# A change to a kernel

A Trainium2 kernel in raw Bass. Each change is traced through the code before it is run; then its result is given, and at the end why.

## The inputs

From the reference program:

~~~python
D_MODEL = 1024
BATCH = 1
SEQ = 1024
DEPTH = 1
DEC_BATCH = 8
DEC_SEQ = 8
PAST_LEN = 8192
PAGE_SIZE = 128
D_MIX = D_MODEL
W_A = D_MIX // 2
W_B = D_MIX - W_A
H_A = 8
H_B = 8
HD_B = W_B // H_B
D_IN = 2 * W_A + 2 * W_B
D_FF = 4 * D_MODEL
CONV_A_WIDTH = 31
CONV_B_WIDTH = 4
RG_C = 8.0
EPS = 1e-6
kernel_name = "hymba_conformer_rglru_adaln_decoder_step"
_drawn_inputs = setup_inputs
def setup_inputs(seed: int = 0) -> dict:
    key = jax.random.key(seed)
    ks = jax.random.split(key, 40)
    f32 = jnp.float32
    def nrm(k, shape, scale):
        return jax.random.normal(k, shape, f32) * scale
    u = jax.random.uniform(ks[0], (DEPTH, W_B), f32, 0.9, 0.999)
    a_base = u ** (1.0 / RG_C)
    lru_lambda = jnp.log(a_base) - jnp.log1p(-a_base)
    return {
        "x_prompt": nrm(ks[1], (BATCH, SEQ, D_MODEL), 1.0),
        "x_sample": nrm(ks[2], (DEC_BATCH, DEC_SEQ, D_MODEL), 1.0),
        "c_prompt": nrm(ks[3], (BATCH, D_MODEL), 1.0),
        "c_sample": nrm(ks[4], (DEC_BATCH, D_MODEL), 1.0),
        "state_conv_a": nrm(ks[5], (DEPTH, DEC_BATCH, CONV_A_WIDTH - 1, W_A), 1.0),
        "state_conv_b": nrm(ks[6], (DEPTH, DEC_BATCH, CONV_B_WIDTH - 1, W_B), 1.0),
        "state_lru_h": nrm(ks[7], (DEPTH, DEC_BATCH, W_B), 0.5),
        "w_ada": nrm(ks[8], (DEPTH, D_MODEL, 6 * D_MODEL), D_MODEL ** -0.5),
        "b_ada": nrm(ks[9], (DEPTH, 6 * D_MODEL), 0.02),
        "g_mix": 1.0 + nrm(ks[10], (DEPTH, D_MODEL), 0.02),
        "w_in": nrm(ks[11], (DEPTH, D_MODEL, D_IN), D_MODEL ** -0.5),
        "b_in": nrm(ks[12], (DEPTH, D_IN), 0.02),
        "conv_a_w": nrm(ks[13], (DEPTH, CONV_A_WIDTH, W_A), CONV_A_WIDTH ** -0.5),
        "conv_a_b": nrm(ks[14], (DEPTH, W_A), 0.02),
        "ln_a_g": 1.0 + nrm(ks[15], (DEPTH, W_A), 0.02),
        "ln_a_b": nrm(ks[16], (DEPTH, W_A), 0.02),
        "conv_b_w": nrm(ks[17], (DEPTH, CONV_B_WIDTH, W_B), CONV_B_WIDTH ** -0.5),
        "conv_b_b": nrm(ks[18], (DEPTH, W_B), 0.02),
        "w_gate_a": nrm(ks[19], (DEPTH, H_B, HD_B, HD_B), HD_B ** -0.5),
        "b_gate_a": nrm(ks[20], (DEPTH, W_B), 0.02),
        "w_gate_x": nrm(ks[21], (DEPTH, H_B, HD_B, HD_B), HD_B ** -0.5),
        "b_gate_x": nrm(ks[22], (DEPTH, W_B), 0.02),
        "lru_lambda": lru_lambda,
        "w_out": nrm(ks[23], (DEPTH, D_MIX, D_MODEL), D_MIX ** -0.5),
        "g_ffn": 1.0 + nrm(ks[24], (DEPTH, D_MODEL), 0.02),
        "w_up": nrm(ks[25], (DEPTH, D_MODEL, D_FF), D_MODEL ** -0.5),
        "w_down": nrm(ks[26], (DEPTH, D_FF, D_MODEL), D_FF ** -0.5),
        "g_final": 1.0 + nrm(ks[27], (D_MODEL,), 0.02),
    }
def setup_inputs(seed=0):
    import zlib
    import numpy as np
    out = dict(_drawn_inputs(seed))
    spreads = {}
    factors = {'g_mix': 2.956,
     'conv_a_b': 8.0,
     'ln_a_g': 22.406,
     'ln_a_b': 23.601,
     'b_gate_a': 8.0,
     'b_gate_x': 8.0,
     'g_ffn': 3.649,
     'g_final': 9.787}
    for name, (base, spread) in spreads.items():
        noise = np.random.default_rng([zlib.crc32(name.encode()), seed]).standard_normal(out[name].shape)
        drawn = base * np.exp(spread * noise) if base else spread * noise
        out[name] = __import__('jax').numpy.asarray(drawn.astype(out[name].dtype))
    for name, factor in factors.items():
        out[name] = (out[name] * factor).astype(out[name].dtype)
    return out
~~~

## The kernel

This version passes the check below. Parts that the changes do not touch are left out, as marked.

~~~python
from contextlib import ExitStack
import concourse.bass as bass
from concourse import mybir
F32 = mybir.dt.float32
F32R = mybir.dt.float32r
ALU = mybir.AluOpType
ACT = mybir.ActivationFunctionType
AX = mybir.AxisListType
P = 128
D = 1024
KD = D // P
SEQ = 1024
NB, TB = 8, 8
SMP = NB * TB
TOK = SEQ + SMP
NT = SEQ // P + 1
WA = 512
J = WA // P
KA, KB = 31, 4
# ... lines 20 to 23 left out
NC = 3
CW = [CH, CH, TOK - 2 * CH]
PROMPT2 = SEQ - 2 * CH
GA_P = KA - 1 + SEQ
GA_S = KA - 1 + TB
GA_W = GA_P + NB * GA_S
RB_P = KB - 1 + SEQ
RB_S = KB - 1 + TB
RB_W = RB_P + NB * RB_S
STEPS_A = KA + 2
EPS = 1e-6
N_ROWS_PAR = 15
C_BIN, C_BADA, C_GMIX, C_GFFN, C_CAB, C_LNG, C_LNB, C_CBB, C_BGA, C_BGX, C_LAM, C_CBW = (
    0, 16, 64, 72, 80, 84, 88, 92, 96, 100, 104, 108)
N_PAR = C_CBW + KB * J
M_SHM, M_SCM, M_GTM, M_SHF, M_SCF, M_GTF = (8 * i for i in range(6))
# ... lines 40 to 46 stand in the diff
def trunk(nc, x_prompt, x_sample, c_prompt, c_sample, state_conv_a, state_conv_b, state_lru_h,
          w_ada, b_ada, g_mix, w_in, b_in, conv_a_w, conv_a_b, ln_a_g, ln_a_b, conv_b_w, conv_b_b,
          w_gate_a, b_gate_a, w_gate_x, b_gate_x, lru_lambda, w_out, g_ffn, w_up, w_down, g_final,
          y_prompt, y_sample, ca_prompt, cb_prompt, h_prompt, ca_sample, cb_sample, h_sample):
    ctx = ExitStack()
    with ctx:
# ... lines 53 to 65 left out
        def sem(name):
            return ctx.enter_context(nc.semaphore(name))
        ident = sb("ident", [P, P])
        mean_w = sb("mean_w", [P, P])
        par = sb("par", [P, N_PAR])
# ... lines 71 to 74 left out
        pick = sb("pick", [P, 9])
# ... lines 76 to 79 left out
        hb = sb("hb", [P, 2, J])
        k4 = sb("k4", [P, 2, J])
        sp = sb("sp", [P, 5, J])
# ... lines 83 to 85 left out
        raw = sb("raw", [P, 2, D])
# ... lines 87 to 91 left out
        w_hi = sb("w_hi", [P, 2, D], F32R)
        w_lo = sb("w_lo", [P, 2, D], F32R)
        stk = sb("stk", [P, KD, P], F32R)
        rx = shared([("conv_a_below", [P, J, TOK], F32), ("smp_prod", [P, 2, SMP, KA], F32)],
                    [("conv_a", [P, J, TOK], F32), ("gel", [P, J, TOK], F32)],
                    [("x2", [P, NT, D], F32)])
        conv_a, smp_prod, gel, x2 = rx["conv_a"], rx["smp_prod"], rx["gel"], rx["x2"]
        rh = shared([("ada0", [P, ADA0, KD, GW], F32)],
                    [("act_hi", [P, KD, TOK], F32R), ("act_lo", [P, KD, TOK], F32R)])
        ada0, act_hi, act_lo = rh["ada0"], rh["act_hi"], rh["act_lo"]
        rw = shared([("ld_sa", [120, 2, WA], F32), ("ld_c", [9, 2, D], F32),
                     ("ld_par", [P, 3, P], F32), ("ld_sb", [NB * (KB - 1), WA], F32)],
# ... lines 104 to 109 stand in the diff
        lru, ga, rec, sg, wb_hi, wb_lo = (rw[n] for n in ("lru", "ga", "rec", "sg", "wb_hi", "wb_lo"))
# ... lines 111 to 116 stand in the diff
        rt = shared([("sq", [P, J, CH], F32)], [("relu", [P, 2, CH], F32), ("relu2", [P, 2, CH], F32)],
                    [("stage", [P, 4, WA], F32)], [("raw_ada", [P, 2, 2 * GW], F32)], [("xn", [P, 2, D], F32)])
        raw_ada = rt["raw_ada"]
        sq, relu, relu2, stage, xn = rt["sq"], rt["relu"], rt["relu2"], rt["stage"], rt["xn"]
        ps = ctx.enter_context(nc.psum_tensor("ps", [P, 8, 512], F32))
        c_in, par_in, sa_in, wg_in = (sem(n) for n in ("c_in", "par_in", "sa_in", "wg_in"))
        x_in = [sem(f"x_in{t}") for t in range(NT)]
        ada0_in = [[sem(f"ada0_in{g}_{h}") for h in range(2)] for g in range(ADA0)]
        raw_in = [sem("raw_in0"), sem("raw_in1")]
        gf_in, stored = sem("gf_in"), sem("stored")
        ada_in = [sem("ada_in0"), sem("ada_in1")]
        staged_out = sem("staged_out")
        pool_set = sem("pool_set")
        pool_ord = sem("pool_ord")
# ... lines 131 to 137 stand in the diff
        std_done, xn_done = sem("std_done"), sem("xn_done")
        tr_done, hf_d, hf_a = sem("tr_done"), sem("hf_d"), sem("hf_a")
        nhi_done, nlo_done = sem("nhi_done"), sem("nlo_done")
        nlo_even, nlo_odd = sem("nlo_even"), sem("nlo_odd")
        sc_done = sem("sc_done")
        hi_ready, lo_ready = sem("hi_ready"), sem("lo_ready")
        strip_a, strip_b = sem("strip_a"), sem("strip_b")
        evac_a, evac_b = sem("evac_a"), sem("evac_b")
        ga_ready, conva_tap, convb_tap = sem("ga_ready"), sem("conva_tap"), sem("convb_tap")
        smp_ready, smp_sum = sem("smp_ready"), sem("smp_sum")
        gated, tails = sem("gated"), sem("tails")
        st_tr, st_cp = sem("st_tr"), sem("st_cp")
        gate_a, gate_x = sem("gate_a"), sem("gate_x")
        a_done, th_done, q_done, m_done, h_done, yb_done = (
            sem(n) for n in ("a_done", "th_done", "q_done", "m_done", "h_done", "yb_done"))
        k_done = sem("k_done")
        mean_done, xc_done, sq_done, var_done, sd_done, xs_done, sig_done, ya_done = (
            sem(n) for n in ("mean_done", "xc_done", "sq_done", "var_done", "sd_done", "xs_done",
# ... lines 156 to 173 left out
        rows = [P] * (NT - 1) + [SMP]
        a_t = [lru[:, j, :] for j in range(J)]
        m_t = [rec[:, j, 0:TOK] for j in range(J)]
        def wait(eng, s, value):
            if not isinstance(value, int) or value > 0:
                eng.wait_ge(s, value)
        def wait_apart(eng, s, value):
            eng.wait_ge(pool_set, 1)
            eng.wait_ge(s, value)
# ... lines 183 to 188 stand in the diff
        def _(sp):
            def load_x(t):
                src = x_prompt[0, t * P:(t + 1) * P, :] if t < NT - 1 else xs_rows
                sp.dma_start(x2[0:rows[t], t, :], src).then_inc(x_in[t], 16)
            def load_piece(n_ge, slot, src, view):
                wait(sp, lo_ready, n_ge)
                dst = raw_k[:, slot, :, :] if view else raw[:, slot, :]
                sp.dma_start(dst, src).then_inc(raw_in[slot], 16)
            def load_ada(m, i):
                wait(sp, ada_lo, 4 * m + i - 1)
                sp.dma_start(raw_ada[:, i % 2, :].rearrange("p (k n) -> p k n", n=GW),
                             wada_v[:, 2 * i:2 * i + 2, bass.ds(m * GW + ADA0 * GW, GW)]).then_inc(ada_in[i % 2], 16)
            sp.wait_ge(c_in, 32)
            for g in range(ADA0):
                for h in range(2):
                    sp.dma_start(ada0[:, g, 4 * h:4 * h + 4, :],
                                 wada_v[:, 4 * h:4 * h + 4, g * GW:(g + 1) * GW]).then_inc(ada0_in[g][h], 16)
# ... lines 206 to 215 left out
            def step(m, nxt, apart=WA):
                if nxt is not None:
                    for s in range(2):
                        load_piece(2 * m + s + 1, s, win_v[:, :, bass.ds(nxt + s * apart, P)], True)
                load_ada(m, 2)
                load_ada(m, 3)
                if nxt is not None:
                    load_ada(m + 1, 0)
                    load_ada(m + 1, 1)
# ... lines 225 to 263 left out
        def _(pool):
# ... lines 265 to 307 left out
            def step(m, glu, first, last):
                if not last:
                    strip_lo(2 * m + 2, 0, strip_a, NC * (m + 1))
                split_ada(4 * m + 2, 0)
                split_ada(4 * m + 3, 1)
                if glu and first:
                    product(m)
                    pool.wait_ge(sa_cp, 2)
                    pool.wait_ge(tr_done, NT)
                if not last:
                    strip_lo(2 * m + 3, 1, strip_b, NC * (m + 1))
                    split_ada(4 * m + 4, 0)
                if glu and not first:
                    product(m)
                if not last:
                    split_ada(4 * m + 5, 1)
                if glu:
                    sample_taps(m, m % 2)
# ... lines 326 to 373 left out
        def _(act):
            ordered = [0]
            def own(ins):
                ordered[0] += 1
                ins.then_inc(act_ord, 1)
                act.wait_ge(act_ord, ordered[0])
# ... lines 380 to 401 left out
            def norm(n, t, src, junk, wait_free):
                wait_free()
                r = rows[t]
                own(act.activation(junk[0:r, 0:D], src[0:r, t, :], ACT.Square, accum_out=ssq[0:r, 0, t:t + 1]))
                act.activation(ssq[0:r, 1, t:t + 1], ssq[0:r, 0, t:t + 1], ACT.Sqrt, scale=1.0 / D,
                               bias=eps[0:r, :]).then_inc(std_done, 1)
# ... lines 408 to 423 left out
            def strip_hi(n, slot, used, count):
                wait(act, used, count)
                hi(n, slot, w_hi[:, slot, :], 16 * (n // 2 + 1))
            def group_rows(g, bank):
                act.activation(ada_rows[:, :], ps[:, bank, :], ACT.Copy).then_inc(rows_out, 1)
            def group_out(g, bank, col):
                act.wait_ge(ada_tr, g + 1)
                for i in range(4):
                    last = act.activation(mod[:, bass.ds(4 * g + i, 1), :], ps[:, bank, col + 9 * i:col + 9 * i + 9].unsqueeze(1),
                                          ACT.Identity, bias=par[:, bass.ds(C_BADA + i + 4 * g, 1)])
                last.then_inc(ada_evac, 1)
            def ada_split(m, i):
                q, slot = 4 * m + i, i % 2
                wait_apart(act, ada_in[slot], 16 * (2 * m + i // 2 + 1))
                wait(act, ada_used, q - 1)
                act.activation(aw_hi[:, slot, :], raw_ada[:, slot, :],
                               ACT.Copy).then_inc(ada_hi, 1)
# ... lines 441 to 477 stand in the diff
                else:
                    act.activation(dst_p(c * CH, PROMPT2), ps[:, src_bank, 0:PROMPT2], func, bias=bias)
                    act.activation(dst_s, ps[:, src_bank, PROMPT2:PROMPT2 + SMP].rearrange("p (b t) -> p b t", t=TB),
                                   func, bias=bias).then_inc(done, 1)
            def value_out(c, bank, j):
                chunk_out(c, bank, lambda o, w: ga[:, j, KA - 1 + o:KA - 1 + o + w], ga_s[:, j, :, KA - 1:GA_S],
                          ACT.Identity, par[:, bass.ds(C_BIN + j, 1)], evac_a)
            def gate_out(c, bank, j):
                chunk_out(c, bank, lambda o, w: sg[:, o:o + w], sg[:, SEQ:TOK].rearrange("p (b t) -> p b t", t=TB),
                          ACT.Sigmoid, par[:, bass.ds(C_BIN + J + j, 1)], evac_b)
# ... lines 488 to 490 left out
            def gelu_out(c, bank, j, done):
                chunk_out(c, bank, lambda o, w: gel[:, j, o:o + w],
                          gel[:, j, SEQ:TOK].rearrange("p (b t) -> p b t", t=TB), ACT.Gelu_apprx_tanh,
                          par[:, bass.ds(C_BIN + 3 * J + j, 1)], done)
            def step(m, first, last, out_a, out_b):
                if not first:
                    wait_apart(act, ada_used, 4 * m)
                    group_rows(m + ADA0 - 1, 6)
                for c in range(NC):
                    if c == 2 and not first:
# ... lines 501 to 507 stand in the diff
                ada_split(m, 2)
                ada_split(m, 3)
                for c in range(NC):
                    wait_apart(act, strip_b, NC * m + c + 1)
                    out_b(c, (c + 1) % 2)
                if not last:
                    act.wait_ge(raw_in[1], 16 * (m + 2))
                    act.activation(w_hi[:, 1, :], raw[:, 1, :], ACT.Copy).then_inc(hi_ready, 1)
# ... lines 516 to 527 stand in the diff
            def gelu_step(q, last):
                def out_a(c, bank):
                    if q == 0 and c == 0:
                        act.wait_ge(smp_sum, J)
# ... lines 532 to 540 stand in the diff
            gelu_step(1, True)
            act.wait_ge(ada_used, 4 * 2 * J)
            group_rows(ADA_G - 1, 6)
            act.wait_ge(ada_tr, ADA_G)
            group_out(ADA_G - 1, 7, 0)
            act.wait_ge(k_done, 3 + 8)
            act.wait_ge(strip_b, NC * 2 * J)
            act.wait_ge(ada_used, 4 * 2 * J)
# ... lines 549 to 656 left out
            def mlp(b, last):
                n = W_MLP0 + 2 + 8 * b
                half = W_MLP0 // 2 + 1 + 4 * b
                def down(i, at, slot):
                    hi(n, slot, wb_hi[:, i, :], 16 * (half + at // 2 + 1))
                def strip(at, slot, count):
                    wait(act, up_done, count)
                    hi(n, slot, w_hi[:, slot, :], 16 * (half + at // 2 + 1))
# ... lines 665 to 705 left out
        def _(dve):
            ordered = [0]
            def own(ins):
                ordered[0] += 1
                ins.then_inc(dve_ord, 1)
                dve.wait_ge(dve_ord, ordered[0])
# ... lines 712 to 741 left out
            def modulate(n, t, scale, shift0, slot, free, lo_sem, slot_lo=None, free_lo=0):
# ... lines 743 to 747 left out
                if t < NT - 1:
# ... lines 749 to 751 left out
                    last.then_inc(hf_d, 1)
                    if lo_sem is not None:
                        dve.wait_ge(hf_a, hfa(n))
                else:
                    hs = hf[:, :, 0:SMP].rearrange("p k (b t) -> p k b t", t=TB)
                    src = ps[:, b:b + 2, :].rearrange("p a (k c) -> p (a k) c", c=P)[:, :, 0:SMP].rearrange(
# ... lines 758 to 762 left out
                    for k in range(KD):
                        last = dve.tensor_tensor(hs[:, k], hs[:, k],
                                                 mod[:, shift0 + k, 1:9].unsqueeze(2).broadcast_to([P, NB, TB]), ALU.add)
                    last.then_inc(hf_d, 1)
                if lo_sem is not None:
                    dve.wait_ge(nhi_done, n + 1)
# ... lines 769 to 798 stand in the diff
                    w = taps(k)
                    win, win_s = src[:, j, k:k + SEQ], src_s[:, j, :, k:k + TB]
                    if k == 0:
                        bias = par[:, bass.ds(bias_col + j, 1)]
                        dve.tensor_scalar(out[:, j, 0:SEQ], win, w, bias, ALU.mult, ALU.add).then_inc(done, 1)
                        dve.tensor_scalar(out_s, win_s, w, bias, ALU.mult, ALU.add).then_inc(done, 1)
                    else:
                        dve.wait_ge(done, 2 * width * j + 2 * k - 1 + base)
                        dve.scalar_tensor_tensor(out=out[:, j, 0:SEQ], in0=win, scalar=w, in1=out[:, j, 0:SEQ],
                                                 op0=ALU.mult, op1=ALU.add).then_inc(done, 1)
                        dve.wait_ge(done, 2 * width * j + 2 * k + base)
                        dve.scalar_tensor_tensor(out=out_s, in0=win_s, scalar=w, in1=out_s,
                                                 op0=ALU.mult, op1=ALU.add).then_inc(done, 1)
            acc = [ps[:, 2 + 2 * n:4 + 2 * n, :].rearrange("p a b -> p (a b)") for n in range(2)]
            def conv_a_tile(j):
                out, out_s, bias = conv_a[:, j, 0:SEQ], conv_a[:, j, SEQ:TOK], par[:, bass.ds(C_CAB + j, 1)]
                for k in range(KA):
                    w, win, a = caw[:, bass.ds(j + k * J, 1)], ga[:, j, k:k + SEQ], acc[k % 2]
                    if k == 0:
                        dve.tensor_scalar(a, win, w, bias, ALU.mult, ALU.add).then_inc(conva_tap, 1)
                    elif k == 1:
                        dve.tensor_scalar(a, win, w, None, ALU.mult).then_inc(conva_tap, 1)
                    else:
                        if k == KA // 4:
                            dve.wait_ge(smp_ready, j + 1)
                            dve.tensor_reduce(out_s, smp_prod[:, j % 2, :, :], AX.X, ALU.add).then_inc(smp_sum, 1)
                        dve.wait_ge(conva_tap, STEPS_A * j + k - 1)
                        dve.scalar_tensor_tensor(out=out if k == KA - 1 else a, in0=win, scalar=w, in1=a,
                                                 op0=ALU.mult, op1=ALU.add).then_inc(conva_tap, 1)
                dve.wait_ge(conva_tap, STEPS_A * j + KA)
                dve.tensor_tensor(out, out, acc[1], ALU.add).then_inc(conva_tap, 1)
                dve.wait_ge(smp_sum, j + 1)
# ... lines 831 to 839 stand in the diff
                    dve.wait_ge(out, NC * (J + 1) + NC * q)
                    j = 2 * q + s
                    conv(rec, rec_s, KB, lambda k: par[:, bass.ds(C_CBW + j + k * J, 1)], cb, j, convb_tap, C_CBB, 0)
            def over_tiles(ap, w):
                return ap.unsqueeze(1).broadcast_to([P, J, w])
            for c in range(NC):
                t0, w = c * CH, CW[c]
                dve.wait_ge(mean_done, c + 1)
                dve.tensor_tensor(conv_a[:, :, t0:t0 + w], conv_a[:, :, t0:t0 + w], over_tiles(ps[:, 2 + c, 0:w], w),
                                  ALU.subtract).then_inc(xc_done, 1)
# ... lines 850 to 889 left out
            def ya_lo(c):
# ... lines 891 to 893 left out
                ins = dve.tensor_tensor(act_lo[:, 0:J, t0:t0 + n], conv_a[:, :, t0:t0 + n],
                                        act_hi[:, 0:J, t0:t0 + n].bitcast(F32), ALU.subtract)
                if c == 2:
                    ins = dve.tensor_tensor(stk[:, 0:J, SMP:P], conv_a[:, :, SEQ:TOK],
# ... lines 898 to 925 left out
            def add_tile(t, bank, first):
                src = ps[:, bank:bank + 2, :].rearrange("p a b -> p (a b)")
# ... lines 928 to 951 left out
            def squares(b):
                for q in range(12):
# ... lines 954 to 961 left out
                    ins = dve.tensor_tensor(wb_lo[:, FI + i, cols], f[:, 0:n], wb_hi[:, FI + i, cols].bitcast(F32),
                                            ALU.subtract)
                    if c == 2:
                        ins = dve.tensor_tensor(stk[:, i, SMP:P], f[:, PROMPT2:CW[c]], stk[:, i, 0:SMP].bitcast(F32),
# ... lines 966 to 980 left out
            def final(t):
# ... lines 982 to 984 left out
                dve.scalar_tensor_tensor(out=x2[0:r, t, :], in0=x2[0:r, t, :], scalar=ssq[0:r, 2, t:t + 1],
                                         in1=raw[0:r, 0, :], op0=ALU.mult, op1=ALU.mult).then_inc(fin_y, 1)
# ... lines 987 to 991 left out
        def _(pe):
            mm = nc.tensor.matmul
            pe.wait_ge(pool_set, 1)
            pe.wait_ge(c_in, 32)
            for k in range(KD):
                last = nc.tensor.transpose(ps[:, 0, 9 * k:9 * k + 9], ld_c[0:9, 0, k * P:(k + 1) * P], ident[0:9, 0:9])
            last.then_inc(c_tr, 1)
            def ada_plain(g):
                for h in range(2):
                    pe.wait_ge(ada0_in[g][h], 16)
# ... lines 1002 to 1009 stand in the diff
            nc.tensor.transpose(ps[:, 1, 256:288], ld_par[0:32, 2, :], ident[0:32, 0:32])
            for j in range(J):
                last = nc.tensor.transpose(ps[:, 1, 288 + 24 * j:312 + 24 * j], ld_sb[:, j * P:(j + 1) * P],
                                           ident[0:24, 0:24])
            last.then_inc(par_tr, 1)
            pe.wait_ge(sa_in, 32)
            for h in range(2):
                for j in range(J):
# ... lines 1018 to 1060 stand in the diff
                    xh, xl = act_hi[:, k, c * CH:c * CH + CW[c]], act_lo[:, k, c * CH:c * CH + CW[c]]
                    out = ps[:, bank, 0:CW[c]]
                    mm(out, wh, xh, start=(k == 0), stop=False)
                    mm(out, wh, xl, start=False, stop=False)
                    last = mm(out, wl, xh, start=False, stop=(k == KD - 1))
                last.then_inc(done, 1)
            def mean(c, bank, src, done):
                for j in range(J):
                    last = mm(ps[:, bank, 0:CW[c]], mean_w[:, :], src(j), start=(j == 0), stop=(j == J - 1))
                last.then_inc(done, 1)
            def mean_a(c):
                if c == 0:
                    pe.wait_ge(conva_tap, STEPS_A * J)
                mean(c, 2 + c, lambda j: conv_a[:, j, c * CH:c * CH + CW[c]], mean_done)
            def var_a(c):
# ... lines 1076 to 1124 stand in the diff
            for j in range(J):
                pe.wait_ge(convb_tap, 2 * KB * (j + 1))
                for g, done, out in ((0, gate_a, evac_a), (1, gate_x, evac_b)):
                    for c in range(NC):
                        if j > 0:
                            pe.wait_ge(out, NC * (2 * J + j) - 2 + c)
                        mm(ps[:, 3 * g + c, 0:CW[c]], wg[:, g, j, :], cb[:, j, c * CH:c * CH + CW[c]],
                           start=True, stop=True).then_inc(done, 1)
            def turn_state(n, bank, r, src):
                wait(pe, st_cp, n - 1)
# ... lines 1135 to 1206 left out
            def mlp(b, first):
                n = W_MLP0 + 8 * b
                for i in range(FI):
                    at = (0, 1, 4, 7)[i]
# ... lines 1211 to 1245 left out
def hfa(n):
    return n + 1 - (n >= NT - 1) - (n >= 2 * NT - 1)
# ... lines 1248 to 1268 left out
~~~

## The check

Each version is built for the chip and then run in the instruction-level simulator with its race detector on. The run must end, and the outputs must be finite and agree with the reference within bounds. A version can fail by a data race, a semaphore race, a deadlock, NaN or inf, wrong values, a read of memory that it has not written, or a refusal by the build. The simulator fills memory that was never written with NaN and refuses most reads of bytes that still belong to an earlier tile. The race detector takes semaphore waits and drains, with what follows from them, as order. Queue order serves between TensorE's matmuls and transposes, except in the row-tile case below; on another engine it does not order a compute instruction's write after an earlier compute instruction's read, whatever the distance. It also counts as data races, when nothing orders them, two engines on one PSUM bank and 32-partition quadrant, reads included; two matmuls from different row tiles of one tiling mode into one bank and quadrant; and two Pool instructions in which different Q7 cores both read or both write the same 16 partitions, the cores being counted from each operand's start partition. A wait on an engine's compute instruction covers its earlier compute instructions. Most reads of SBUF or PSUM bytes last written under another tensor's name are refused, padding included.

## Change 1, to the kernel above

~~~diff
--- before.py
+++ after.py
@@ -40,7 +40,7 @@
 GW = 512
 ADA0 = 4
 ADA_G = 6 * D // GW
-AHEAD = 4
+ADA_PLAIN = 2
 C_LO = 32
 W_OUT0 = 16
 W_MLP0 = W_OUT0 + KD
@@ -104,6 +104,7 @@
                     [("lru", [P, J, TOK], F32), ("ga", [P, J, GA_W], F32), ("rec", [P, J, RB_W], F32),
                      ("sg", [P, TOK], F32), ("ada_rows", [P, GW], F32),
                      ("tail_p", [P, J, KA - 1], F32)],
+                    [("above_h", [P, J, TOK], F32), ("ada_h", [P, J, GA_W], F32R), ("ada_l", [P, J, RB_W], F32R)],
                     [("aw_hi", [P, 2, D], F32R), ("aw_lo", [P, 2, D], F32R)],
                     [("wb_hi", [P, KD, D], F32R), ("wb_lo", [P, KD, D], F32R)])
         ld_sa, ld_c, ld_par, ld_sb = (rw[n] for n in ("ld_sa", "ld_c", "ld_par", "ld_sb"))
@@ -111,6 +112,7 @@
         tail_p = rw["tail_p"]
         cb = ga[:, :, 0:TOK]
         ada_rows, aw_hi, aw_lo = rw["ada_rows"], rw["aw_hi"], rw["aw_lo"]
+        ada_h, ada_l = rw["ada_h"][:, :, KA - 1:KA - 1 + D], rw["ada_l"][:, :, KB - 1:KB - 1 + D]
         rg = shared([("gt_p", [P, D], F32), ("gt_s", [SMP, D], F32)],
                     [("wg", [P, 2, J, P], F32), ("rstd", [P, TOK], F32)])
         wg, rstd, gt_p, gt_s = rg["wg"], rg["rstd"], rg["gt_p"], rg["gt_s"]
@@ -131,7 +133,7 @@
         act_ord, dve_ord = sem("act_ord"), sem("dve_ord")
         c_sig, c_silu, c_tr, c_cp = sem("c_sig"), sem("c_silu"), sem("c_tr"), sem("c_cp")
         par_tr, par_cp, sa_tr, sa_cp = sem("par_tr"), sem("par_cp"), sem("sa_tr"), sem("sa_cp")
-        ada0_used = sem("ada0_used")
+        ada0_used, ada0_hi, ada0_lo, ada0_free = (sem(n) for n in ("ada0_used", "ada0_hi", "ada0_lo", "ada0_free"))
         ada_hi, ada_lo, ada_used = sem("ada_hi"), sem("ada_lo"), sem("ada_used")
         rows_out, ada_tr, ada_evac = sem("rows_out"), sem("ada_tr"), sem("ada_evac")
         c_zero = sem("c_zero")
@@ -183,6 +185,8 @@
         def up_bank(i, c):
             return 3 * (i % 2) + (c + 2) % NC
         def bank_pair(n):
+            if n < NT:
+                return (4, 2, 6)[n % 3]
             return 4 if n % 2 == 0 else 6
         block = ctx.enter_context(nc.Block())
         @block.sync
@@ -441,37 +445,45 @@
             def rows9(g):
                 act.wait_ge(ada0_used, g + 1)
                 act.activation(ada_rows[0:9, :], ps[0:9, 6 + g % 2, :], ACT.Copy).then_inc(rows_out, 1)
+            def ada0_high(e):
+                g, i = ADA_PLAIN + e // 4, e % 4
+                act.wait_ge(ada0_in[g][i // 2], 16)
+                wait(act, ada0_free, e - 3)
+                act.activation(ada_h[:, e % 4, :], ada0[:, g, 2 * i:2 * i + 2, :].rearrange("p a b -> p (a b)"),
+                               ACT.Copy).then_inc(ada0_hi, 1)
+            def norm_x(t):
+                norm(t, t, x2, sg, lambda: act.wait_ge(x_in[t], 16))
             act.wait_ge(pool_set, 3)
-            for g in range(ADA0):
-                for t in ((0,), (1, 2), (3, 4), (5, 6))[g]:
-                    norm(t, t, x2, sg, lambda: act.wait_ge(x_in[t], 16))
-                rows9(g)
-                if g == 0:
-                    act.wait_ge(par_cp, 1)
-                if g == ADA0 - 1:
-                    for s in range(2):
-                        strip_hi(s, s, strip_a, 0)
-                group_out(g, 0, P + 36 * g)
-            for t in range(7, NT):
-                norm(t, t, x2, sg, lambda: act.wait_ge(x_in[t], 16))
+            norm_x(0)
+            norm_x(1)
+            for e in range(4):
+                ada0_high(e)
+            norm_x(2)
+            rows9(0)
+            norm_x(3)
+            act.wait_ge(par_cp, 1)
+            group_out(0, 0, P)
+            norm_x(4)
+            rows9(1)
+            for e in range(4, 8):
+                ada0_high(e)
+                if e < 6:
+                    norm_x(e + 1)
+            group_out(1, 0, P + 36)
+            act.wait_ge(ada0_used, 3)
+            group_rows(2, 6)
+            norm_x(7)
+            act.wait_ge(ada0_used, 4)
+            group_out(2, 0, P + 72)
+            group_rows(3, 7)
+            norm_x(8)
+            group_out(3, 0, P + 108)
+            for s in range(2):
+                strip_hi(s, s, strip_a, 0)
             act.wait_ge(sc_done, 1)
-            for t in range(NT):
-                if t == NT - 1:
-                    act.wait_ge(pool_set, 5)
-                    for g, w in ((0, w_gate_a), (1, w_gate_x)):
-                        for half in range(2):
-                            at = slice(64 * half, 64 * half + 64)
-                            act.dma_start(wg[at, g, :, at],
-                                          w[0].rearrange("(j h) i o -> h i j o", h=2)[half]).then_inc(wg_in, 16)
+            act.wait_ge(sa_tr, 2)
+            def modulate_x(t):
                 modulate(t, t, sc_m, M_SHM, t % 2, nlo_odd if t % 2 else nlo_even, t // 2)
-            lam = par[:, C_LAM:C_LAM + J]
-            own(act.activation(sp[:, 0, :], lam, ACT.Abs))
-            act.activation(sp[:, 1, :], sp[:, 0, :], ACT.Exp, scale=-1.0).then_inc(k_done, 1)
-            act.wait_ge(k_done, 2)
-            act.activation(sp[:, 3, :], sp[:, 2, :], ACT.Ln).then_inc(k_done, 1)
-            act.wait_ge(sa_tr, 2)
-            ada_split(0, 0)
-            ada_split(0, 1)
             def chunk_out(c, src_bank, dst_p, dst_s, func, bias, done):
                 if c < 2:
                     act.activation(dst_p(c * CH, CH), ps[:, src_bank, 0:CH], func, bias=bias).then_inc(done, 1)
@@ -501,7 +513,7 @@
                         wait_apart(act, ada_tr, m + ADA0)
                         group_out(m + ADA0 - 1, 7, 0)
                     wait_apart(act, strip_a, NC * m + c + 1)
-                    out_a(c, 2 if first and c == 2 else c % 2)
+                    out_a(c, c % 2)
                 if not last:
                     act.wait_ge(raw_in[0], 16 * (m + 2))
                     act.activation(w_hi[:, 0, :], raw[:, 0, :], ACT.Copy).then_inc(hi_ready, 1)
@@ -516,12 +528,44 @@
                 if not last:
                     ada_split(m + 1, 0)
                     ada_split(m + 1, 1)
-            def glu_step(j, first):
+            def glu_step(j):
                 def out_b(c, bank):
                     if c == 0:
                         act.wait_ge(ga_ready, 2 * j + 1)
                     gate_out(c, bank, j)
-                step(j, first, False, lambda c, bank: value_out(c, bank, j), out_b)
+                step(j, False, False, lambda c, bank: value_out(c, bank, j), out_b)
+            def first_out(c):
+                act.wait_ge(strip_a, c + 1)
+                value_out(c, 0, 0)
+                act.wait_ge(strip_b, c + 1)
+                gate_out(c, 1, 0)
+            for t in range(6):
+                modulate_x(t)
+            act.wait_ge(ga_ready, 1)
+            first_out(0)
+            modulate_x(6)
+            modulate_x(7)
+            first_out(1)
+            modulate_x(8)
+            act.wait_ge(pool_set, 5)
+            for g, w in ((0, w_gate_a), (1, w_gate_x)):
+                for half in range(2):
+                    at = slice(64 * half, 64 * half + 64)
+                    act.dma_start(wg[at, g, :, at], w[0].rearrange("(j h) i o -> h i j o", h=2)[half]).then_inc(wg_in, 16)
+            first_out(2)
+            ada_split(0, 0)
+            ada_split(0, 1)
+            for s in range(2):
+                act.wait_ge(raw_in[s], 32)
+                act.activation(w_hi[:, s, :], raw[:, s, :], ACT.Copy).then_inc(hi_ready, 1)
+                if s == 0:
+                    ada_split(0, 2)
+                    ada_split(0, 3)
+            ada_split(1, 0)
+            ada_split(1, 1)
+            lam = par[:, C_LAM:C_LAM + J]
+            own(act.activation(sp[:, 0, :], lam, ACT.Abs))
+            act.activation(sp[:, 1, :], sp[:, 0, :], ACT.Exp, scale=-1.0).then_inc(k_done, 1)
             def rec_step(q):
                 step(q + J, False, False, lambda c, bank: rec_out(c, bank, 2 * q, evac_a),
                      lambda c, bank: rec_out(c, bank, 2 * q + 1, evac_b))
@@ -532,9 +576,10 @@
                     gelu_out(c, bank, 2 * q, evac_a)
                 step(q + J + J // 2, False, last, out_a,
                      lambda c, bank: gelu_out(c, bank, 2 * q + 1, evac_b))
-            glu_step(0, True)
             with act.Fori(1, J) as j:
-                glu_step(j, False)
+                glu_step(j)
+            act.wait_ge(k_done, 2)
+            act.activation(sp[:, 3, :], sp[:, 2, :], ACT.Ln).then_inc(k_done, 1)
             with act.Fori(0, J // 2) as q:
                 rec_step(q)
             gelu_step(0, False)
@@ -769,30 +814,32 @@
                     cols = slice(t * P, t * P + rows[t])
                     dve.tensor_tensor(act_lo[:, :, cols], hf[:, :, 0:rows[t]], act_hi[:, :, cols].bitcast(F32),
                                       ALU.subtract).then_inc(lo_sem, 1)
-            for t in range(NT):
+            def ada0_low(e):
+                g, i = ADA_PLAIN + e // 4, e % 4
+                dve.wait_ge(ada0_hi, e + 1)
+                dve.tensor_tensor(ada_l[:, e % 4, :], ada0[:, g, 2 * i:2 * i + 2, :].rearrange("p a b -> p (a b)"),
+                                  ada_h[:, e % 4, :].bitcast(F32), ALU.subtract).then_inc(ada0_lo, 1)
+            def scale_x(t):
                 scale_rows(t, t, x2, x2[0:rows[t], t, :])
+            scale_x(0)
+            scale_x(1)
+            for e in range(4):
+                ada0_low(e)
+            for t in range(2, 5):
+                scale_x(t)
+            for e in range(4, 8):
+                dve.wait_ge(ada0_free, e - 3)
+                ada0_low(e)
+                if e < 6:
+                    scale_x(e + 1)
+            scale_x(7)
+            scale_x(8)
             dve.wait_ge(ada_evac, ADA0)
             scales(sc_m, M_SCM, C_GMIX)
             dve.wait_ge(sc_done, 1)
             for t in range(NT):
                 modulate(t, t, sc_m, M_SHM, t % 2, t - 1, None if t % 2 else nlo_even, nlo_odd if t % 2 else nlo_even,
                          t // 2)
-            dve.wait_ge(par_cp, 1)
-            dve.wait_ge(k_done, 1)
-            e_, u_, ln_, w_ = (sp[:, n, :] for n in (1, 2, 3, 4))
-            dve.tensor_scalar(u_, e_, 1.0, None, ALU.add).then_inc(k_done, 1)
-            dve.wait_ge(k_done, 3)
-            own(dve.tensor_scalar(w_, u_, -1.0, None, ALU.add))
-            own(dve.tensor_tensor(e_, e_, w_, ALU.subtract))
-            own(dve.reciprocal(w_, u_))
-            own(dve.tensor_tensor(e_, e_, w_, ALU.mult))
-            own(dve.tensor_tensor(ln_, ln_, e_, ALU.add))
-            own(dve.tensor_scalar(w_, par[:, C_LAM:C_LAM + J], -1.0, 0.0, ALU.mult, ALU.max))
-            own(dve.tensor_tensor(ln_, ln_, w_, ALU.add))
-            dve.tensor_scalar(k4[:, 0, :], ln_, 4.0, None, ALU.mult).then_inc(k_done, 2)
-            dve.tensor_scalar(k4[:, 1, :], ln_, -4.0, None, ALU.mult).then_inc(k_done, 2)
-            dve.tensor_scalar(hb[:, 0, :], par[:, C_BGA:C_BGA + J], 0.5, None, ALU.mult).then_inc(k_done, 2)
-            dve.tensor_scalar(hb[:, 1, :], par[:, C_BGX:C_BGX + J], 0.5, None, ALU.mult).then_inc(k_done, 2)
             def conv(src, src_s, width, taps, out, j, done, bias_col, base):
                 out_s = out[:, j, SEQ:TOK].rearrange("p (b t) -> p b t", t=TB)
                 for k in range(width):
@@ -831,9 +878,27 @@
                 dve.tensor_scalar(out_s, out_s, bias, None, ALU.add).then_inc(conva_tap, 1)
                 dve.wait_ge(conva_tap, STEPS_A * (j + 1))
             dve.wait_ge(sa_cp, 2)
-            with dve.Fori(0, J) as j:
+            dve.wait_ge(ga_ready, 3)
+            conv_a_tile(0)
+            dve.wait_ge(par_cp, 1)
+            dve.wait_ge(k_done, 1)
+            e_, u_, ln_, w_ = (sp[:, n, :] for n in (1, 2, 3, 4))
+            dve.tensor_scalar(u_, e_, 1.0, None, ALU.add).then_inc(k_done, 1)
+            with dve.Fori(1, J) as j:
                 dve.wait_ge(ga_ready, 2 * j + 3)
                 conv_a_tile(j)
+            dve.wait_ge(k_done, 3)
+            own(dve.tensor_scalar(w_, u_, -1.0, None, ALU.add))
+            own(dve.tensor_tensor(e_, e_, w_, ALU.subtract))
+            own(dve.reciprocal(w_, u_))
+            own(dve.tensor_tensor(e_, e_, w_, ALU.mult))
+            own(dve.tensor_tensor(ln_, ln_, e_, ALU.add))
+            own(dve.tensor_scalar(w_, par[:, C_LAM:C_LAM + J], -1.0, 0.0, ALU.mult, ALU.max))
+            own(dve.tensor_tensor(ln_, ln_, w_, ALU.add))
+            dve.tensor_scalar(k4[:, 0, :], ln_, 4.0, None, ALU.mult).then_inc(k_done, 2)
+            dve.tensor_scalar(k4[:, 1, :], ln_, -4.0, None, ALU.mult).then_inc(k_done, 2)
+            dve.tensor_scalar(hb[:, 0, :], par[:, C_BGA:C_BGA + J], 0.5, None, ALU.mult).then_inc(k_done, 2)
+            dve.tensor_scalar(hb[:, 1, :], par[:, C_BGX:C_BGX + J], 0.5, None, ALU.mult).then_inc(k_done, 2)
             dve.wait_ge(tails, 1)
             with dve.Fori(0, J // 2) as q:
                 for s, out in ((0, evac_a), (1, evac_b)):
@@ -1002,8 +1067,51 @@
                     for k in range(4 * h, 4 * h + 4):
                         last = mm(ps[0:9, 6 + g % 2, :], c_t[:, k, :], ada0[:, g, k, :], start=(k == 0), stop=(k == KD - 1))
                 last.then_inc(ada0_used, 1)
+            def ada(i, bank, wh, wl, used):
+                for h in range(2):
+                    c = stk[:, 2 * i + h, :]
+                    mm(ps[:, bank, :], c, wh[:, h * GW:(h + 1) * GW], start=(i == 0 and h == 0), stop=False)
+                    last = mm(ps[:, bank, :], c, wl[:, h * GW:(h + 1) * GW], start=False, stop=(i == 3 and h == 1))
+                last.then_inc(used, 1)
+            def group_turn(g, bank, col):
+                pe.wait_ge(rows_out, g + 1)
+                for i in range(4):
+                    last = mm(ps[:, bank, col + 9 * i:col + 9 * i + 9], ada_rows[:, i * P:(i + 1) * P], pick[:, :],
+                              start=True, stop=True)
+                last.then_inc(ada_tr, 1)
+            def turn(n, t, src):
+                pe.wait_ge(xn_done, n + 1)
+                if n < NT:
+                    wait(pe, hf_d, n - 2)
+                    if n >= 3:
+                        pe.wait_ge(hf_a, hfa(n - 3))
+                else:
+                    pe.wait_ge(hf_d, n - 1)
+                    pe.wait_ge(hf_a, hfa(n - 2))
+                b, r = bank_pair(n), rows[t]
+                for k in range(KD):
+                    last = nc.tensor.transpose(ps[:, b + k // 4, (k % 4) * P:(k % 4) * P + r],
+                                               src[0:r, k * P:(k + 1) * P], ident[0:r, 0:r])
+                last.then_inc(tr_done, 1)
+            def turn9(g):
+                pe.wait_ge(rows_out, g + 1)
+                for i in range(4):
+                    at = P + 36 * g + 9 * i
+                    last = mm(ps[:, 0, at:at + 9], ada_rows[0:9, i * P:(i + 1) * P], ident[0:9, 0:9], start=True, stop=True)
+                last.then_inc(ada_tr, 1)
+            def ada_parts(e):
+                pe.wait_ge(ada0_hi, e + 1)
+                pe.wait_ge(ada0_lo, e + 1)
+                ada(e % 4, 6 + e // 4, ada_h[:, e % 4, :], ada_l[:, e % 4, :], ada0_free)
+            def group_turn0(g):
+                pe.wait_ge(rows_out, g + 1)
+                for i in range(4):
+                    at = P + 36 * g + 9 * i
+                    last = mm(ps[:, 0, at:at + 9], ada_rows[:, i * P:(i + 1) * P], pick[:, :], start=True, stop=True)
+                last.then_inc(ada_tr, 1)
             pe.wait_ge(c_silu, 1)
             ada_plain(0)
+            ada_plain(1)
             pe.wait_ge(par_in, 16 * N_ROWS_PAR)
             nc.tensor.transpose(ps[:, 1, 0:N_PAR], ld_par[0:N_PAR, 0, :], ident[0:N_PAR, 0:N_PAR])
             nc.tensor.transpose(ps[:, 1, P:P + KA * J], ld_par[0:KA * J, 1, :], ident[0:KA * J, 0:KA * J])
@@ -1018,43 +1126,21 @@
                     last = nc.tensor.transpose(ps[:, 2 + h, 120 * j:120 * j + 120], ld_sa[:, h, j * P:(j + 1) * P],
                                                ident[0:120, 0:120])
                 last.then_inc(sa_tr, 1)
-            def ada(i, bank, wh, wl, used):
-                for h in range(2):
-                    c = stk[:, 2 * i + h, :]
-                    mm(ps[:, bank, :], c, wh[:, h * GW:(h + 1) * GW], start=(i == 0 and h == 0), stop=False)
-                    last = mm(ps[:, bank, :], c, wl[:, h * GW:(h + 1) * GW], start=False, stop=(i == 3 and h == 1))
-                last.then_inc(used, 1)
-            def group_turn(g, bank, col):
-                pe.wait_ge(rows_out, g + 1)
-                for i in range(4):
-                    last = mm(ps[:, bank, col + 9 * i:col + 9 * i + 9], ada_rows[:, i * P:(i + 1) * P], pick[:, :],
-                              start=True, stop=True)
-                last.then_inc(ada_tr, 1)
-            def turn(n, t, src):
-                pe.wait_ge(xn_done, n + 1)
-                if n >= 2:
-                    pe.wait_ge(hf_d, n - 1)
-                    pe.wait_ge(hf_a, hfa(n - 2))
-                b, r = bank_pair(n), rows[t]
-                for k in range(KD):
-                    last = nc.tensor.transpose(ps[:, b + k // 4, (k % 4) * P:(k % 4) * P + r],
-                                               src[0:r, k * P:(k + 1) * P], ident[0:r, 0:r])
-                last.then_inc(tr_done, 1)
-            def turn9(g):
-                pe.wait_ge(rows_out, g + 1)
-                for i in range(4):
-                    at = P + 36 * g + 9 * i
-                    last = mm(ps[:, 0, at:at + 9], ada_rows[0:9, i * P:(i + 1) * P], ident[0:9, 0:9], start=True, stop=True)
-                last.then_inc(ada_tr, 1)
-            for g in range(1, ADA0):
-                if g >= 2:
-                    pe.wait_ge(rows_out, g - 1)
-                ada_plain(g)
-                turn9(g - 1)
-            turn(0, 0, x2[:, 0, :])
-            turn9(ADA0 - 1)
             pe.wait_ge(c_cp, 2)
             pe.wait_ge(c_zero, 2)
+            turn9(0)
+            for e in range(8):
+                if e % 4 == 0:
+                    pe.wait_ge(rows_out, 1 + e // 4)
+                ada_parts(e)
+                if e == 2:
+                    turn9(1)
+                if e == 4:
+                    turn(0, 0, x2[:, 0, :])
+                if e == 6:
+                    group_turn0(2)
+            turn(1, 1, x2[:, 1, :])
+            group_turn0(3)
             def strip(slot, bank, c, done):
                 for k in range(KD):
                     wh, wl = w_hi[:, slot, k * P:(k + 1) * P], w_lo[:, slot, k * P:(k + 1) * P]
@@ -1076,49 +1162,53 @@
                 pe.wait_ge(sq_done, c + 1)
                 wait(pe, sd_done, c)
                 mean(c, 7, lambda j: sq[:, j, 0:CW[c]], var_done)
-            def step(m, first, last=False):
+            def step(m, last=False):
                 for s, done in ((0, strip_a), (1, strip_b)):
-                    if first and s == 0:
-                        for t in (1, 2, 3, 4):
-                            turn(t, t, x2[:, t, :])
                     pe.wait_ge(hi_ready, 2 * m + s + 1)
                     pe.wait_ge(lo_ready, 2 * m + s + 1)
                     for c in range(NC):
-                        if first and s == 0:
-                            for t in ((), (5, 6, 7), (8,))[c]:
-                                turn(t, t, x2[:, t, :])
-                            pe.wait_ge(nhi_done, min(3 * c + 3, NT))
-                            pe.wait_ge(nlo_even, (2, 3, 5)[c])
-                            pe.wait_ge(nlo_odd, (1, 3, 4)[c])
                         out, count = ((evac_b, NC * m - 1), (evac_b, NC * m), (evac_a, NC * m + 1),
                                       (evac_a, NC * m + 2), (evac_a, NC * m + 3), (evac_b, NC * m + 1))[3 * s + c]
-                        if first and s == 0:
-                            strip(0, c, c, done)
-                        else:
-                            wait(pe, out, count)
-                            strip(s, (s + c) % 2, c, done)
-                        if c == 0 and s == 0 and not first:
+                        wait(pe, out, count)
+                        strip(s, (s + c) % 2, c, done)
+                        if c == 0 and s == 0:
                             group_turn(m + ADA0 - 1, 7, 0)
-                        if first:
-                            pieces = () if s == 0 else ((0,), (1,), (2, 3))[c]
-                        else:
-                            pieces = ((), (2 * s,), (2 * s + 1,))[c]
-                        for i in pieces:
-                            pe.wait_ge(ada_hi, 4 * m + i + 1)
-                            pe.wait_ge(ada_lo, 4 * m + i + 1)
-                            if i == 0 and first:
-                                pe.wait_ge(hf_d, NT)
-                                pe.wait_ge(hf_a, hfa(NT - 1))
-                            ada(i, 6, aw_hi[:, i % 2, :], aw_lo[:, i % 2, :], ada_used)
+                        for i in ((), (2 * s,), (2 * s + 1,))[c]:
+                            ada_piece(m, i)
                         if last and s == 1:
                             mean_a(c)
+            def ada_piece(m, i):
+                pe.wait_ge(ada_hi, 4 * m + i + 1)
+                pe.wait_ge(ada_lo, 4 * m + i + 1)
+                ada(i, 6, aw_hi[:, i % 2, :], aw_lo[:, i % 2, :], ada_used)
+            def first_step():
+                for t in range(2, 6):
+                    turn(t, t, x2[:, t, :])
+                for c in range(NC):
+                    for t in ((), (6, 7), (8,))[c]:
+                        turn(t, t, x2[:, t, :])
+                    pe.wait_ge(nhi_done, min(3 * c + 3, NT))
+                    pe.wait_ge(nlo_even, (2, 3, 5)[c])
+                    pe.wait_ge(nlo_odd, (1, 3, 4)[c])
+                    for s, done, out in ((0, strip_a, evac_a), (1, strip_b, evac_b)):
+                        if c == 0:
+                            pe.wait_ge(hi_ready, s + 1)
+                            pe.wait_ge(lo_ready, s + 1)
+                        else:
+                            pe.wait_ge(out, c)
+                        strip(s, s, c, done)
+                pe.wait_ge(hf_d, NT)
+                pe.wait_ge(hf_a, hfa(NT - 1))
+                for i in range(4):
+                    ada_piece(0, i)
+                pe.wait_ge(evac_a, NC)
             pe.wait_ge(par_cp, 4)
             pe.wait_ge(sa_cp, 2)
             pe.wait_ge(ada_evac, ADA0)
-            step(0, True)
+            first_step()
             with pe.Fori(1, 2 * J - 1) as m:
-                step(m, False)
-            step(2 * J - 1, False, True)
+                step(m)
+            step(2 * J - 1, True)
             group_turn(ADA_G - 1, 7, 0)
             pe.wait_ge(wg_in, 64)
             pe.wait_ge(xc_done, NC)
~~~

### Trace

1. The hunks, in order.
- Constants: `AHEAD` goes, `ADA_PLAIN = 2` comes.
- `rw` gains a generation: `above_h` [P,4,TOK], `ada_h` [P,J,GA_W] F32R, `ada_l` [P,J,RB_W] F32R. Views cut columns 30..1054 and 3..1027.
- Semaphores `ada0_hi`, `ada0_lo`, `ada0_free`.
- `bank_pair(n)` for n < 9 becomes (4, 2, 6)[n % 3].
- ACT: preamble reordered, `ada0_high`, `first_out`, softplus moved late.
- DVE: `ada0_low` between `scale_x`; softplus after the first conv tile and after the loop.
- PE: groups 2 and 3 run split; `turn` waits change; `first_step` interleaves both strips; `step` loses `first`.

2. Layout of the new generation. TOK = 1088, GA_W = 1054 + 8·38 = 1358, RB_W = 1027 + 8·11 = 1115. `above_h` lies over `lru`, `ada_h` over `ga`, `ada_l` over `rec`; sizes match, so the space does not grow. `sg`, `ada_rows` and `tail_p` lie beyond 4·(4·1088 + 4·1358 + 4·1115) = 56,976 bytes and stay free for norm junk and rows. The old loads ld_sa (4 KiB), ld_c (8 KiB), ld_par (1.5 KiB), ld_sb (2 KiB) total about 15.5 KiB and lie in `lru`'s 17,408 bytes. So `ada_h` does not touch them. The later `aw_hi`, `aw_lo` take 16 KiB from 0, also in `lru`: they do not touch `ada_h` either.

3. Why columns 30 and 3? `ga[:, j, 30:1054]` is the prompt value area, written by `value_out`, and `rec[:, j, 3:1027]` the prompt area written by `rec_out`. Padding (columns 0..29) and sample state, copied early, are thereby kept from being overwritten. Each tile j of `ga` is fully rewritten in 30..1054 before the convolution reads it. A read through the `ga` name of bytes last written as `ada_h` would need an unwritten column, and chunks 0..2 cover 1024.

4. Group 2, 3 ordering on ACT. `ada0_high(e)`: g = 2 + e//4, i = e%4, wait `ada0_in[g][i//2]` at 16, then `ada0_free >= e-3`. For e = 4: 1, so the PE has finished e = 0, the last user of slot 0. DVE's read of slot 0 in `ada0_low(0)`: PE waited `ada0_lo >= 1` before that matmul, so it is ordered. DVE `ada0_low(4)` waits `ada0_free >= 1`, closing `ada_l` slot 0. For e = 7 it is 4 on both. No slot is overwritten early. The rearrange "p a b -> p (a b)" over two adjacent GW rows is contiguous.

5. Stationary `stk` in `ada`: 128 columns hold c parts; written before `c_cp`/`c_zero`. PE now waits `c_cp` 2 and `c_zero` 2 before `turn9(0)` and `ada_parts`. `pool_set` 1 is waited on; the line that writes `pick` is left out.

6. Do the `ada0` waits deadlock? PE: ada_plain(0), ada_plain(1) into banks 6 and 7, par transposes into bank 1, sa transposes into banks 2, 3. turn9(0) needs rows_out 1. ACT: norm 0, 1, high 0..3 (e-3 ≤ 0: no wait), norm 2, rows9(0) (ada0_used 1) gives rows_out 1; norm 3; par_cp; group_out(0) needs ada_tr 1 from turn9(0). Then rows9(1) gives rows_out 2. PE e = 0: rows_out 1, so bank 6 is evacuated; e = 2 then turn9(1) needs rows_out 2, which ACT reaches after group_out(0). PE e = 3; e = 4 waits rows_out 2, bank 7 clear. ACT high(4) needs ada0_free 1. After e = 4 PE does turn(0), needing xn_done 1: DVE's scale_x(0) is first. No cycle.

7. `ada0_used` 3 and 4: ACT waits `ada0_used >= 3` before `group_rows(2, 6)`. Who raises it to 3? `ada_plain` gives one each for g = 0, 1, so 2. The split pieces call `ada(..., ada0_free)`, which increments `ada0_free`, not `ada0_used`, in the printed code. Is there a printed line raising `ada0_used` elsewhere? PE's only printed increments are `last.then_inc(ada0_used, 1)` in `ada_plain`. `ada(e % 4, ..., ada0_free)` increments once per piece, 8 in all. Lines left out sit before the change and belong to the old text, where `ada_plain` ran 4 times and gave 4.

8. Check against unprinted places: the old total was `ADA0` = 4 by `ada_plain(0)` plus `range(1, ADA0)`, and `rows9(g)` waited `g + 1`, up to 4, consistent with these being the only increments. An extra increment elsewhere would have made those waits loose. After the change `ada_plain` is called for 0 and 1 only. So the value stays 2, and ACT stops at `act.wait_ge(ada0_used, 3)`.

9. Consequences. ACT never writes rows_out 3; PE runs e = 5, 6 and then `group_turn0(2)` waits `rows_out >= 3` for ever. DVE's `ada0_low(7)` needs `ada0_free` 4 and gets it (e = 3 done), so it goes on to `scale_x(7)`, waiting on ACT's norm 7, which follows the stuck wait. All three stop. Even with a proper count, a second question arises: `group_turn0(2)` stands after e = 6, and group 2 ends at e = 3, so its place is not the cause.

10. Remaining places, briefly. `turn(0)` uses banks 4, 5; `turn(1)` banks 2, 3, with `sa_cp` waited only after `turn(1)`; at n = 1 `wait(pe, hf_d, -1)` is void. Copying from banks 2, 3 by the sa evacuation (its engine and lines left out) is not visibly ordered before `turn(1)`, other than through `xn_done`. This would be a possible bank race, though it lies past the block: PE stops at `group_turn0(2)`, before `turn(1)`.

11. `turn(2)` uses banks 6, 7 after `group_turn0(3)`, whose rows_out 4 covers both. Softplus: `k_done` runs 1, 2, 3 across ACT Exp, DVE add, ACT Ln, with DVE adding 8; `k_done` 11 fits `3 + 8`. `first_out` waits strips per chunk, and PE waits `evac_a`/`evac_b >= c`; consistent.

12. Weighing: the starved `ada0_used` wait occurs on every schedule and comes before `turn(1)`. Nothing printed supplies counts 3 and 4. The forecast is a hang, with ACT at `ada0_used >= 3`, PE at `rows_out >= 3` and DVE behind ACT's norm 7.

Verdict before the run: it deadlocks (chance of passing: 5 in 100).

### Result

The version deadlocked.

~~~text
DeadlockException: Deadlock detected!
simulate(): machine quiescent with 38 timeline(s) still parked — deadlock:
  core 0 I-2267: parked on SemWait { wait: SyncWait { sync_type: semaphore, id: 151, ant_name: Some("std_done"), wait_mode: sem_ge_imm, wait_value: Some(8), wait_reg: None }, receive_overhead_ns: 7 }
  core 0 I-390: parked on SemWait { wait: SyncWait { sync_type: semaphore, id: 161, ant_name: Some("hi_ready"), wait_mode: sem_ge_imm, wait_value: Some(1), wait_reg: None }, receive_overhead_ns: 35 }
[cut]
~~~

## Trying a fix

Step 7 found this. The printed `std_done` wait for 8 is `scale_x(7)`; `norm_x(7)` stands behind `act.wait_ge(ada0_used, 3)`. The `hi_ready` wait is likely the Pool's; the rest is cut. ACT must count the split pieces where they are counted: `ada0_free` 4, then 8.

~~~diff
--- before.py
+++ after.py
@@ -471,8 +471,8 @@
                     norm_x(e + 1)
             group_out(1, 0, P + 36)
-            act.wait_ge(ada0_used, 3)
+            act.wait_ge(ada0_free, 4)
             group_rows(2, 6)
             norm_x(7)
-            act.wait_ge(ada0_used, 4)
+            act.wait_ge(ada0_free, 8)
             group_out(2, 0, P + 72)
             group_rows(3, 7)
~~~

The PE reaches `ada0_free` 4 after the last piece of group 2 and 8 after that of group 3, so each `group_rows` reads a finished bank and no wait cycle arises. The 8 also orders `value_out` after the last reads of `ada_h`. Two risks rest on left-out lines: a wait there for `ada0_used` 4, and the copies out of banks 2 and 3 before `turn(1)`, which likely precede `scale_x(0)`. Chance of passing: 85 in 100.

The patched version passed the check.

The run confirms that `ada0_free` 4 and 8 free all engines; the patched version was not run on a chip. The patch cures the fault and keeps the order of work that the change set. The wait for 4 repeats one that ACT has already made in `ada0_high(7)`, so the run does not test it alone. The tries guessed at left-out lines for the `hi_ready` waiter, another `ada0_used` wait and the copies before `turn(1)`; the pass does not print them.

## Why change 1 failed

The rule that decides the case comes from the code: a wait for more than the sum of all increments of its semaphore is never met, whatever the schedule. A chip would hang too; the Trainium skill on debugging hangs lists unsatisfiable semaphore waits as a cause.

In the kernel before the change, `ada_plain` ran four times, so counts 3 and 4 were reached.

The trace in hindsight. The forecast of a deadlock was right. Steps 7, 8 and 9 decided it, and they hold.

Step 8 inferred from the old call count that no left-out line increments `ada0_used`; the deadlock and the two-line repair support that. Step 5 left the write of `pick` open, and step 10 the copy out of banks 2 and 3 before `turn(1)`. The patched version keeps both, and its pass shows that the check found no race there; the lines that order them are not printed.

To carry over. When part of a loop's work moves to a new path that increments a different semaphore, recount the old semaphore's final value and compare it with every wait that remains on it.
